# GLA body: PSUM placement of the per-head intra-tile score products and their masked copy to SBUF

A Trainium2 kernel in Tile, reviewed for correctness before it was run.

## The reference

~~~python
import math
import jax, jax.numpy as jnp
from jax import lax
import numpy as np
D_MODEL = 1024
BATCH = 1
SEQ = 1024
DEPTH = 2
MEM_LEN = 256
EPS = 1e-6
GLA_HEADS = 4
GLA_DV = 96
GLA_DK = 48
GLA_QK = GLA_HEADS * GLA_DK
GLA_WIDTH = GLA_HEADS * GLA_DV
GLA_GATE_RANK = 16
GLA_TAU = 16.0
GLA_CHUNK = 64
CONV_WIDTH = 256
CONV_K = 3
MLA_HEADS = 6
MLA_NOPE = 64
MLA_ROPE = 32
MLA_V = 64
MLA_Q_RANK = 256
MLA_KV_RANK = 256
MLA_WIDTH = MLA_HEADS * MLA_V
ROPE_BASE = 10000.0
Q_BLOCK = 128
D_MIX = GLA_WIDTH + CONV_WIDTH + MLA_WIDTH
MEM_HEADS = 4
MEM_HEAD_DIM = 128
MEM_INNER = MEM_HEADS * MEM_HEAD_DIM
IN_SPLITS = (GLA_QK, GLA_QK, GLA_WIDTH, GLA_GATE_RANK, GLA_WIDTH,
             CONV_WIDTH, CONV_WIDTH, CONV_WIDTH, CONV_WIDTH,
             MLA_Q_RANK, MLA_KV_RANK, MLA_ROPE, MLA_WIDTH)
IN_WIDTH = sum(IN_SPLITS)
kernel_name = 'hybrid_gla_shortconv_mla_memory_trunk'
def _split_points():
    pts, acc = [], 0
    for s in IN_SPLITS[:-1]:
        acc += s
        pts.append(acc)
    return pts
def rms_norm(x, g):
    xf = x.astype(jnp.float32)
    y = xf * lax.rsqrt(jnp.mean(xf * xf, axis=-1, keepdims=True) + EPS)
    return (y * g.astype(jnp.float32)).astype(x.dtype)
def rope_tables(positions):
    inv_freq = 1.0 / (ROPE_BASE ** (jnp.arange(0, MLA_ROPE, 2, dtype=jnp.float32) / MLA_ROPE))
    ang = positions.astype(jnp.float32)[..., None] * inv_freq
    return jnp.cos(ang), jnp.sin(ang)
def apply_rope(x, cos, sin):
    half = MLA_ROPE // 2
    xf = x.astype(jnp.float32)
    x1, x2 = xf[..., :half], xf[..., half:]
    c, s = cos[:, :, None, :], sin[:, :, None, :]
    return jnp.concatenate([x1 * c - x2 * s, x2 * c + x1 * s], axis=-1).astype(x.dtype)
def gla_chunked(q, k, v, log_a):
    B, S, H, dk = q.shape
    dv = v.shape[-1]
    C = GLA_CHUNK
    N = S // C
    def chunks(t):
        return t.astype(jnp.float32).reshape(B, N, C, H, t.shape[-1]).transpose(0, 3, 1, 2, 4)
    qf = chunks(q) * (dk ** -0.5)
    kf, vf, la = chunks(k), chunks(v), chunks(log_a)
    b = jnp.cumsum(la, axis=3)
    b_last = b[:, :, :, -1:, :]
    q_dec = qf * jnp.exp(b)
    k_inv = kf * jnp.exp(-b)
    k_end = kf * jnp.exp(b_last - b)
    mask = jnp.tril(jnp.ones((C, C), dtype=bool))
    A = jnp.einsum('bhncd,bhnjd->bhncj', q_dec, k_inv)
    A = jnp.where(mask, A, 0.0)
    o_intra = jnp.einsum('bhncj,bhnjv->bhncv', A, vf)
    U = jnp.einsum('bhncd,bhncv->bhndv', k_end, vf)
    decay = jnp.exp(b_last[:, :, :, 0, :])
    def step(state, inp):
        u, d = inp
        return d[..., None] * state + u, state
    init = jnp.zeros((B, H, dk, dv), jnp.float32)
    _, s_prev = lax.scan(step, init, (U.transpose(2, 0, 1, 3, 4), decay.transpose(2, 0, 1, 3)))
    s_prev = s_prev.transpose(1, 2, 0, 3, 4)
    o_inter = jnp.einsum('bhncd,bhndv->bhncv', q_dec, s_prev)
    o = o_intra + o_inter
    return o.transpose(0, 2, 3, 1, 4).reshape(B, S, H, dv)
def causal_attention_blocks(q, k, v, scale):
    B, S, H, D = q.shape
    Dv = v.shape[-1]
    nb = S // Q_BLOCK
    qb = q.reshape(B, nb, Q_BLOCK, H, D).transpose(1, 0, 2, 3, 4)
    key_pos = jnp.arange(S)
    def one_block(args):
        qblk, start = args
        s = jnp.einsum('bqhd,bkhd->bhqk', qblk, k).astype(jnp.float32) * scale
        qpos = start + jnp.arange(Q_BLOCK)
        allowed = key_pos[None, :] <= qpos[:, None]
        s = jnp.where(allowed, s, -1e30)
        p = jax.nn.softmax(s, axis=-1).astype(v.dtype)
        return jnp.einsum('bhqk,bkhd->bqhd', p, v)
    out = lax.map(one_block, (qb, jnp.arange(nb) * Q_BLOCK))
    return out.transpose(1, 0, 2, 3, 4).reshape(B, S, H, Dv)
def hybrid_mixer(xn, cos, sin, w_in, gla_w_gate, gla_b_gate, gla_norm, conv_w,
                 mla_q_norm, mla_w_uq, mla_kv_norm, mla_w_ukv, w_out):
    B, S, _ = xn.shape
    proj = xn @ w_in
    (gq, gk, gv, glr, ggate, cc, cb, ch, cgate,
     cq, ckv, kr, mgate) = jnp.split(proj, _split_points(), axis=-1)
    z = glr @ gla_w_gate + gla_b_gate
    log_a = (jax.nn.log_sigmoid(z.astype(jnp.float32)) / GLA_TAU).reshape(B, S, GLA_HEADS, GLA_DK)
    o_gla = gla_chunked(gq.reshape(B, S, GLA_HEADS, GLA_DK),
                        gk.reshape(B, S, GLA_HEADS, GLA_DK),
                        gv.reshape(B, S, GLA_HEADS, GLA_DV), log_a)
    o_gla = rms_norm(o_gla, gla_norm).astype(xn.dtype).reshape(B, S, GLA_WIDTH)
    o_gla = o_gla * jax.nn.silu(ggate)
    u = cc * ch
    conv = lax.conv_general_dilated(u, conv_w[:, None, :].astype(u.dtype), window_strides=(1,),
                                    padding=[(CONV_K - 1, 0)],
                                    dimension_numbers=('NWC', 'WIO', 'NWC'),
                                    feature_group_count=CONV_WIDTH)
    o_conv = cb * conv * jax.nn.silu(cgate)
    qh = (rms_norm(cq, mla_q_norm) @ mla_w_uq).reshape(B, S, MLA_HEADS, MLA_NOPE + MLA_ROPE)
    q_full = jnp.concatenate([qh[..., :MLA_NOPE], apply_rope(qh[..., MLA_NOPE:], cos, sin)], axis=-1)
    kvh = (rms_norm(ckv, mla_kv_norm) @ mla_w_ukv).reshape(B, S, MLA_HEADS, MLA_NOPE + MLA_V)
    k_rope = apply_rope(kr.reshape(B, S, 1, MLA_ROPE), cos, sin)
    k_full = jnp.concatenate([kvh[..., :MLA_NOPE],
                              jnp.broadcast_to(k_rope, (B, S, MLA_HEADS, MLA_ROPE))], axis=-1)
    v_mla = kvh[..., MLA_NOPE:]
    o_mla = causal_attention_blocks(q_full, k_full, v_mla, 1.0 / math.sqrt(MLA_NOPE + MLA_ROPE))
    o_mla = o_mla.reshape(B, S, MLA_WIDTH) * jax.nn.silu(mgate)
    return jnp.concatenate([o_gla, o_conv, o_mla], axis=-1) @ w_out
def memory_cross_attention(hn, mem, norm_mem, wq, wk, wv, wo):
    B, S, _ = hn.shape
    M = mem.shape[1]
    memn = rms_norm(mem, norm_mem)
    q = (hn @ wq).reshape(B, S, MEM_HEADS, MEM_HEAD_DIM)
    k = (memn @ wk).reshape(B, M, MEM_HEADS, MEM_HEAD_DIM)
    v = (memn @ wv).reshape(B, M, MEM_HEADS, MEM_HEAD_DIM)
    s = jnp.einsum('bshd,bmhd->bhsm', q, k).astype(jnp.float32) / math.sqrt(MEM_HEAD_DIM)
    p = jax.nn.softmax(s, axis=-1).astype(v.dtype)
    o = jnp.einsum('bhsm,bmhd->bshd', p, v).reshape(B, S, MEM_INNER)
    return o @ wo
def setup_inputs(seed: int = 0) -> dict:
    key = jax.random.key(seed)
    ks = jax.random.split(key, 24)
    f32 = jnp.float32
    def dense(k, fan_in, fan_out):
        return jax.random.normal(k, (DEPTH, fan_in, fan_out), f32) * (fan_in ** -0.5)
    def gain(k, n):
        return 1.0 + 0.02 * jax.random.normal(k, (DEPTH, n), f32)
    x = jax.random.normal(ks[0], (BATCH, SEQ, D_MODEL), f32)
    mem = jax.random.normal(ks[1], (BATCH, MEM_LEN, D_MODEL), f32)
    offset = jax.random.randint(ks[2], (BATCH, 1), 0, 1024, dtype=jnp.int32)
    positions = jnp.arange(SEQ, dtype=jnp.int32)[None, :] + offset
    return {
        'x': x,
        'mem': mem,
        'positions': positions,
        'norm_mix': gain(ks[3], D_MODEL),
        'w_in': dense(ks[4], D_MODEL, IN_WIDTH),
        'gla_w_gate': dense(ks[5], GLA_GATE_RANK, GLA_QK),
        'gla_b_gate': 0.02 * jax.random.normal(ks[6], (DEPTH, GLA_QK), f32),
        'gla_norm': gain(ks[7], GLA_DV),
        'conv_w': jax.random.normal(ks[8], (DEPTH, CONV_K, CONV_WIDTH), f32) * (CONV_K ** -0.5),
        'mla_q_norm': gain(ks[9], MLA_Q_RANK),
        'mla_w_uq': dense(ks[10], MLA_Q_RANK, MLA_HEADS * (MLA_NOPE + MLA_ROPE)),
        'mla_kv_norm': gain(ks[11], MLA_KV_RANK),
        'mla_w_ukv': dense(ks[12], MLA_KV_RANK, MLA_HEADS * (MLA_NOPE + MLA_V)),
        'w_out': dense(ks[13], D_MIX, D_MODEL),
        'norm_xattn': gain(ks[14], D_MODEL),
        'norm_mem': gain(ks[15], D_MODEL),
        'mem_wq': dense(ks[16], D_MODEL, MEM_INNER),
        'mem_wk': dense(ks[17], D_MODEL, MEM_INNER),
        'mem_wv': dense(ks[18], D_MODEL, MEM_INNER),
        'mem_wo': dense(ks[19], MEM_INNER, D_MODEL),
        'norm_final': 1.0 + 0.02 * jax.random.normal(ks[20], (D_MODEL,), f32),
    }
def reference(x, mem, positions, norm_mix, w_in, gla_w_gate, gla_b_gate, gla_norm, conv_w,
              mla_q_norm, mla_w_uq, mla_kv_norm, mla_w_ukv, w_out, norm_xattn, norm_mem,
              mem_wq, mem_wk, mem_wv, mem_wo, norm_final):
    cos, sin = rope_tables(positions)
    h = x
    for l in range(DEPTH):
        h = h + hybrid_mixer(rms_norm(h, norm_mix[l]), cos, sin, w_in[l], gla_w_gate[l],
                             gla_b_gate[l], gla_norm[l], conv_w[l], mla_q_norm[l], mla_w_uq[l],
                             mla_kv_norm[l], mla_w_ukv[l], w_out[l])
        h = h + memory_cross_attention(rms_norm(h, norm_xattn[l]), mem, norm_mem[l],
                                       mem_wq[l], mem_wk[l], mem_wv[l], mem_wo[l])
    return rms_norm(h, norm_final)
_drawn_inputs = setup_inputs
def setup_inputs(seed=0):
    import zlib
    import numpy as np
    out = dict(_drawn_inputs(seed))
    spreads = {}
    factors = {'gla_b_gate': 8.0,
     'gla_norm': 5.538,
     'mla_q_norm': 8.0,
     'mla_kv_norm': 8.0,
     'norm_xattn': 8.0,
     'norm_mem': 8.0,
     'norm_final': 2.95}
    for name, (base, spread) in spreads.items():
        noise = np.random.default_rng([zlib.crc32(name.encode()), seed]).standard_normal(out[name].shape)
        drawn = base * np.exp(spread * noise) if base else spread * noise
        out[name] = __import__('jax').numpy.asarray(drawn.astype(out[name].dtype))
    for name, factor in factors.items():
        out[name] = (out[name] * factor).astype(out[name].dtype)
    return out
~~~

## The kernel before

This version failed with a data race:

~~~text
PsumBankConflict: PSUM bank conflict (core 0): PE WRITE(at0_0_0_1113) and the earlier PE WRITE(at0_0_0_1113) both use PSUM bank 1, partitions 0-31, and nothing orders them: the earlier instruction is PE instruction #445 and engine PE is only synchronized with PE instructions through #423. PSUM collision: two Tensor Engine matmuls from different row tiles (stationary operands at SBUF partitions 0 and 64, tiling mode 64x128) write the same PSUM bank quadrant (partitions 0-127 and 0-127) without ordering. The PE array runs different row tiles of one tiling mode concurrently; on trn2 this is NRT error 1004 (PSUM_COLLISION) at 4 or more fp32 columns per matmul and silently wrong sums at 1-2 columns. Order the two with a semaphore wait, or put them on different banks. (neuron-cc's scheduler fences such pairs, in a pass concourse does not run; Tile serializes the accesses to each PSUM bank.)
Prior Instruction I-1114 :  PE Matmult out=[dt.float32@at0_0_0_1113_set:[[512, 128], [1, 128]]] in=[dt.float32@gq0_0_0_200_set:[[512, 64], [1, 128]], dt.float32@gk0_0_0_202_set:[[512, 64], [1, 128]]] start_tensor_calc=True stop_tensor_calc=True tile_size=(64, 128) tile_position=(0, 0) 
[cut]
~~~

Parts that the change does not touch are left out, as marked.

~~~python
import math
from contextlib import ExitStack, nullcontext
import numpy as np
import concourse.bass as bass
import concourse.tile as tile
from concourse import mybir
from concourse._compat import with_exitstack
F32 = mybir.dt.float32
F32R = mybir.dt.float32r
I32 = mybir.dt.int32
U32 = mybir.dt.uint32
AF = mybir.ActivationFunctionType
ALU = mybir.AluOpType
AX = mybir.AxisListType
P = 128
D = 1024
S = 1024
NT = S // P
KT = D // P
DEPTH = 2
MEM = 256
EPS = 1e-6
DK = 48
DV = 96
CH = 64
TAU = 16.0
HEADS = 6
MHEADS = 4
SCALE = 1.0 / math.sqrt(96)
XSCALE = 1.0 / math.sqrt(128)
NWIN = 25
NEG = -1e30
# ... lines 33 to 50 left out
BUFS = {"s": 59, "p": 9, "pt": 4, "tq": 1, "gt": 4}
BANKS = {"mm": 1, "S": 4, "t": 2, "v": 1}
PAIR = {
# ... lines 54 to 58 left out
ON_VECTOR = {
# ... lines 60 to 62 left out
class Trunk:
    def __init__(self, ctx, tc, A, depth=DEPTH, dbg=None):
# ... lines 65 to 69 left out
        self.cp = ctx.enter_context(tc.tile_pool(name="cp", bufs=1))
        self.sp = ctx.enter_context(tc.tile_pool(name="sp", bufs=1))
        self.wp = ctx.enter_context(tc.tile_pool(name="wp", bufs=1))
        self.mp = ctx.enter_context(tc.tile_pool(name="mp", bufs=1))
        self.dp = ctx.enter_context(tc.tile_pool(name="dp", bufs=1, space=bass.MemoryType.DRAM))
        self.pp = ctx.enter_context(tc.tile_pool(name="pp", bufs=1, space=bass.MemoryType.PSUM))
    def g(self, name, dtype=F32, tag="s", shape=None):
        return self.sp.tile(shape or [P, 512], dtype, tag=tag, bufs=BUFS[tag], name=name)
# ... lines 78 to 81 left out
    def psum(self, tag, name, shape=None):
        return self.pp.tile(shape or [P, 512], F32, tag=tag, bufs=BANKS[tag], name=name)
    def small(self, name, n=4):
        return self.mp.tile([P, n], F32, tag="small", bufs=16, name=name)
    def wraw(self, ap, shape, name):
        raw = self.wp.tile(shape, F32, tag="wr", bufs=2, name=name + "_r")
        self.nc.sync.dma_start(raw, ap)
        return raw
    def wsplit(self, raw, shape, name, eng=None, pin=False):
        hi = self.wp.tile(shape, F32R, tag="w", bufs=6, name=name + "_h")
        lo = self.wp.tile(shape, F32R, tag="w", bufs=6, name=name + "_l")
# ... lines 93 to 121 left out
    def setup(self):
# ... lines 123 to 127 left out
        self.ones = cp.tile([P, P], F32R, name="ones")
        nc.vector.tensor_copy(self.ones, one)
        self.eps = cp.tile([P, 1], F32, name="eps")
        nc.vector.memset(self.eps, EPS)
        self.gains = cp.tile([P, A["gains"].shape[1]], F32, name="gains")
        nc.sync.dma_start(self.gains, A["gains"])
        self.ngbias = cp.tile([P, 2 * DEPTH], F32, name="ngbias")
    def setup2(self):
        nc, A, cp = self.nc, self.A, self.cp
        self.ident = cp.tile([P, P], F32, name="ident")
        nc.sync.dma_start(self.ident, A["c_ident"])
        self.tri = cp.tile([P, P], F32, name="tri")
        nc.sync.dma_start(self.tri, A["c_tri"])
        self.gmask = cp.tile([P, P], F32, name="gmask")
        nc.sync.dma_start(self.gmask, A["c_gmask"])
        cm = self.g("cmaskr", tag="pt", shape=[P, 256])
        nc.sync.dma_start(cm, A["c_cmask"])
        self.cmask = cp.tile([P, 256], mybir.dt.bfloat16, name="cmask")
# ... lines 146 to 148 left out
        self.dup = cp.tile([P, P], F32R, name="dup")
# ... lines 150 to 154 left out
        for i in range(2):
            a = cp.tile([P, 2 * P], F32, name=f"atb{i}")
            nc.gpsimd.memset(a, 0.0)
            self.atb.append(a)
        self.atn = 0
        self.stb = [[cp.tile([P, 2 * DV], F32, name=f"stb{p}_{i}") for i in range(2)] for p in range(2)]
# ... lines 161 to 166 left out
    def rope_args(self):
        nc, A, cp = self.nc, self.A, self.cp
        self.te = cp.tile([P, S], F32, name="te")
        self.to = cp.tile([P, S], F32, name="to")
        posi = self.g("posi", I32, "p")
        for c in range(2):
            nc.sync.dma_start(
                posi[64 * c : 64 * c + 64], A["positions"][:, c * 512 : c * 512 + 512].broadcast_to([64, 512])
            )
        e = nc.vector
# ... lines 177 to 216 left out
    def norm_sums(self, hi, lo, out, n, name, scale, tag, pin=False):
        nc = self.nc
        ps = self.psum(tag, f"{name}_ms")
        for i, part in enumerate((hi, lo)):
            ins = nc.tensor.matmul(ps, self.ones, part, start=i == 0, stop=i == 1)
            if pin:
                self.pin(ins)
# ... lines 224 to 231 left out
    def absorb(self, m, ht, c, name, src=None, acc_eng=None, tag="pt"):
        nc = self.nc
        l, what = self.norm_of
        if c == 0:
            self.xn.append(([None, None], [None, None]))
            if m == 0:
                self.acc = self.g2(f"{name}_acc", tag="p")
# ... lines 239 to 252 left out
    def mm3(self, ps, a, b, first, last, **k):
        nc = self.nc
        nc.tensor.matmul(ps, a[0], b[0], start=first, stop=False, **k)
        nc.tensor.matmul(ps, a[0], b[1], start=False, stop=False, **k)
        self.last_mm = nc.tensor.matmul(ps, a[1], b[0], start=False, stop=last, **k).ins
    def proj(self, ps, w, xs, c):
        n = len(xs)
# ... lines 260 to 262 left out
    def prelude(self):
        nc, A = self.nc, self.A
        self.hd = [[self.dp.tile([P, 512], F32, name=f"hd{m}_{c}") for c in range(2)] for m in range(KT)]
# ... lines 266 to 289 left out
        self.wfirst = [
            [self.wp.tile([P, KT, P], F32R, tag="w", bufs=6, name=f"win0_{i}_{n}") for n in "hl"] for i in range(3)
# ... lines 292 to 299 left out
    def first_products(self):
# ... lines 301 to 322 left out
        def product(i, c, *ks):
            for k in ks:
                if k == 0:
                    pss[i][c] = self.psum(tags[i][c], f"{names[i]}_ps{c}")
                a = tuple(t[:, k] for t in self.wfirst[i])
                b = tuple(t[c] for t in self.x1[k])
                for n, (u, v) in enumerate(((0, 0), (0, 1), (1, 0))):
                    self.last_mm = self.pin(nc.tensor.matmul(
                        pss[i][c], a[u], b[v], start=k + n == 0, stop=(k, n) == (KT - 1, 2)
                    )).ins
# ... lines 333 to 367 left out
        for k in range(5):
            square(k, 1)
            product(0, 1, k)
            product(1, 1, k)
        self.norm_sums(nh, nl, self.R[0], D, "n1_0_0", None, "t", pin=True)
        for k in range(5, KT):
            square(k, 1)
# ... lines 375 to 379 left out
        q1 = self.in_q(0, 1, PAIR["q1"])
        self.apart = True
        with self.tc.issue_after(self.last_mm):
            next(q1)
        self.apart = False
        self.norm_sums(nh, nl, self.R[1], D, "n1_0_1", None, "t", pin=True)
        evict(1)
        run(q1)
    def mem_prelude(self):
        nc, A = self.nc, self.A
        self.memd = [self.dp.tile([P, 2, MEM], F32, name=f"memd{g}") for g in range(4)]
        ms = []
        for t in range(2):
# ... lines 393 to 401 left out
            for f in range(2):
                nc.vector.tensor_scalar(s[f], s[f], r[:, 0:1], None, op0=ALU.mult)
            ms.append(s)
            yield
        for g in range(4):
            ps = self.psum("t", f"memt_{g}")
            for j in range(2):
                k = 2 * g + j
                for t in range(2):
                    nc.tensor.transpose(
                        ps[:, j * MEM + t * P : j * MEM + (t + 1) * P],
                        ms[t][k // 4][:, (k % 4) * P : (k % 4 + 1) * P], self.ident,
# ... lines 414 to 418 left out
    def win(self, l, i, name, dst, tags=("mm", "S")):
        w = self.wtile(self.A["w_in"][l, i], f"win{l}_{i}", eng=self.pick("win", i))
        for c in range(2):
            ps = self.psum(tags[c], f"{name}_ps{c}")
            self.proj(ps, w, self.x1, c)
            if self.apart:
                yield
            self.last_evict = self.nc.vector.tensor_tensor(dst(c), ps, self.R[c], op=ALU.mult).ins
            yield
    def silu(self, g, name):
        nc = self.nc
        tmp = self.g(name, tag="gt")
        nc.scalar.activation(tmp, g, AF.Abs)
        nc.scalar.activation(tmp, tmp, AF.Exp, scale=-1.0)
        nc.scalar.activation(tmp, tmp, AF.Ln, bias=1.0)
        nc.vector.scalar_tensor_tensor(tmp, g, 0.0, tmp, op0=ALU.min, op1=ALU.subtract)
        nc.scalar.activation(tmp, tmp, AF.Exp)
        self.mul(nc.gpsimd, g, g, tmp)
    def gate(self, l, i, dram, name):
        gs = []
        def dst(c):
            gs.append(self.g(f"{name}_{c}", tag="gt"))
            return gs[-1]
        n = 0
        for _ in self.win(l, i, name, dst, PAIR[name[:2]]):
            self.silu(gs[n], f"{name}s_{n}")
            self.nc.sync.dma_start(dram[n], gs[n])
            n += 1
            yield
    def in_q(self, l, p, tags=("mm", "S")):
        self.gq[p] = self.g2(f"gq{l}_{p}")
        yield from self.win(l, 5 * p, f"gq{l}_{p}", lambda c: self.gq[p][c], tags)
    def in_k(self, l, p, tags=("mm", "S")):
        self.gk[p] = self.g2(f"gk{l}_{p}")
        yield from self.win(l, 5 * p + 1, f"gk{l}_{p}", lambda c: self.gk[p][c], tags)
    def in_v(self, l, f, tags=("mm", "S")):
        self.vf[f] = self.g2(f"vf{l}_{f}")
        yield from self.win(l, 2 + f, f"gv{l}_{f}", lambda c: self.vf[f][c], tags)
    def v_tokens(self, l):
        nc = self.nc
        for t in range(NT):
            ps = self.psum("t", f"gvt{l}_{t}")
            for f in range(3):
                nc.tensor.transpose(
                    ps[:, f * P : (f + 1) * P], self.vf[f][t // 4][:, (t % 4) * P : (t % 4 + 1) * P], self.ident
                )
            self.gv[t] = self.g(f"gv{l}_{t}", shape=[P, 384])
            nc.scalar.copy(self.gv[t], ps[:, :384])
            if t % 2 == 1:
                yield
    def gla_front(self, l, p):
        nc = self.nc
        bias = self.gain(l, "gbias", p)
        tot = self.mp.tile([P, 2 * NT], F32, tag="tot", bufs=2, name=f"tot{l}_{p}")
        dec = self.mp.tile([P, NT], F32, tag="dec", bufs=2, name=f"dec{l}_{p}")
        self.dec[p] = dec
        q = self.gq[p]
        for c in range(2):
            a = self.g(f"gla_a{l}_{p}_{c}", tag="p")
            b = self.g(f"gla_b{l}_{p}_{c}", tag="p")
            ps = self.psum("t", f"z{l}_{p}_{c}")
            nc.tensor.matmul(ps, self.wg[:, p, :], self.glr[c][0:80], start=True, stop=True)
            nc.scalar.activation(a, ps, AF.Abs, bias=bias)
            nc.scalar.activation(b, ps, AF.Relu, bias=self.ngbias[:, 2 * l + p : 2 * l + p + 1], scale=-1.0)
            nc.scalar.activation(a, a, AF.Exp, scale=-1.0)
            nc.scalar.activation(a, a, AF.Ln, bias=1.0)
            nc.gpsimd.tensor_tensor(b, b, a, op=ALU.add)
            for j in (0, 256):
                js = slice(j, j + 256)
                nc.vector.tensor_tensor_scan(a[:, js], self.cmask, b[:, js], 0.0, op0=ALU.mult, op1=ALU.add)
            tc8 = tot[:, 8 * c : 8 * c + 8]
            nc.vector.tensor_copy(tc8, a.rearrange("p (n c) -> p n c", c=CH)[:, :, CH - 1])
            first = a.rearrange("p (t n c) -> p t n c", n=2, c=CH)[:, :, 0]
            nc.vector.tensor_tensor(
                first, first, tc8.rearrange("p (t n) -> p t n", n=2)[:, :, 0:1].broadcast_to([P, 4, CH]),
                op=ALU.subtract,
            )
            yield
            nc.scalar.activation(b, a, AF.Exp, scale=-1.0 / TAU)
            nc.scalar.activation(a, a, AF.Exp, scale=1.0 / TAU)
            nc.vector.scalar_tensor_tensor(q[c], q[c], self.gain(l, "gqs", p), b, op0=ALU.mult, op1=ALU.mult)
            self.mul(nc.gpsimd, self.gk[p][c], self.gk[p][c], a)
            yield
        n = NT - 1
        ends = tot[:, 1 : 2 * n + 1].rearrange("p (t n) -> p t n", n=2)[:, :, 0]
        starts = tot[:, 2 : 2 * n + 2].rearrange("p (t n) -> p t n", n=2)[:, :, 0]
        nc.vector.tensor_tensor(dec[:, 0:n], ends, starts, op=ALU.add)
        nc.scalar.activation(dec[:, 0:n], dec[:, 0:n], AF.Exp, scale=-1.0 / TAU)
    def gla_start(self, l):
        nc = self.nc
        self.dec = [None, None]
        raw = self.g(f"wgr{l}", tag="pt", shape=[80, 2, P])
        nc.sync.dma_start(raw, self.A["w_gate"][l])
        self.wg = self.g(f"wg{l}", F32R, shape=[80, 2, P])
        nc.scalar.copy(self.wg, raw)
        self.sub(nc.vector, self.wg[64:80], raw[64:80], self.wg[64:80])
        self.glr = self.g2(f"glr{l}", F32R)
        for c in range(2):
            z, q = self.glr[c], self.gq[0][c]
            nc.scalar.copy(z[0:80], q[0:80])
            self.sub(nc.vector, z[32:48], q[0:16], z[0:16])
            nc.scalar.copy(z[64:80], q[0:16])
        self.kr = self.g2(f"kr{l}")
        for c in range(2):
            for dst, (q, r) in enumerate(((0, 64), (1, 0), (1, 0), (0, 64))):
                nc.sync.dma_start(self.kr[c][dst * 16 : dst * 16 + 16], self.gq[q][c][r : r + 16])
    def gla_body(self, l, p):
        nc = self.nc
        q, k, dec = self.gq[p], self.gk[p], self.dec[p]
        Q = None
        st = None
        for t in range(NT):
            c = t // 4
            ts = slice((t % 4) * P, (t % 4 + 1) * P)
            if t % 4 == 0:
                ps = self.psum("t", f"kTps{l}_{p}_{t}")
                for j in range(4):
                    nc.tensor.transpose(ps[:, j * P : (j + 1) * P], k[c][:, j * P : (j + 1) * P], self.ident)
                kT = self.g(f"kT{l}_{p}_{t}", shape=[P, 4, P])
                nc.scalar.copy(kT, ps.rearrange("p (j c) -> p j c", j=4))
            gv = self.gv[t]
            pair = slice(2 * p * DV, 2 * (p + 1) * DV)
            at = self.psum("S", f"at{l}_{p}_{t}")
            for h in range(2):
                hs = slice(64 * h, 64 * h + 64)
                nc.tensor.matmul(at[:, h * P : (h + 1) * P], k[c][hs, ts], q[c][hs, ts], start=True, stop=True)
            ab = self.atb[self.atn % 2]
            self.atn += 1
            nc.vector.copy_predicated(
                ab.rearrange("p (h c) -> p h c", h=2),
                self.gmask.bitcast(U32).rearrange("p (o c) -> p o c", o=1).broadcast_to([P, 2, P]),
                at[:, : 2 * P].rearrange("p (h c) -> p h c", h=2),
            )
            if t % 2 == 0:
                osb = self.g(f"osb{l}_{p}_{t}", tag="p", shape=[P, 2, 192])
            o = self.psum("v", f"o{l}_{p}_{t}")
            for h in range(2):
                oc = slice(h * DV, (h + 1) * DV)
                nc.tensor.matmul(
                    o[:, oc], ab[:, h * P : (h + 1) * P], gv[:, (2 * p + h) * DV : (2 * p + h + 1) * DV],
                    start=True, stop=st is None, skip_group_check=True,
                )
            if st is not None:
                nc.tensor.matmul(o[:, 0:192], q[c][:, ts], st, start=False, stop=True, skip_group_check=True)
            if t < NT - 1:
                u = self.psum("S", f"up{l}_{p}_{t}")
                nc.tensor.matmul(u[:, 0:192], kT[:, t % 4, :], gv[:, pair], start=True, stop=True)
                if Q is None:
                    Q = self.mp.tile([P, 192], F32, tag="Q", bufs=2, name=f"Q{l}_{p}")
                    nc.vector.tensor_copy(Q, u[:, 0:192])
                else:
                    nc.vector.scalar_tensor_tensor(
                        Q, Q, dec[:, t - 1 : t], u[:, 0:192], op0=ALU.mult, op1=ALU.add
                    )
                st = self.stb[p][t % 2]
                for h in range(2):
                    hs, hd = slice(64 * h, 64 * h + 64), slice(h * DV, (h + 1) * DV)
                    nc.scalar.activation(st[hs, hd], Q[hs, hd], AF.Copy, scale=dec[hs, t : t + 1])
            nc.scalar.copy(osb[:, t % 2, :], o[:, 0:192])
            if t % 2 == 1:
                sq = self.g(f"osq{l}_{p}_{t}", tag="p", shape=[P, 2, 192])
                self.mul(nc.gpsimd, sq, osb, osb)
                ms = self.small(f"oms{l}_{p}_{t}", 4)
                nc.vector.tensor_reduce(ms, sq.rearrange("p t (h d) -> p (t h) d", d=DV), axis=AX.X, op=ALU.add)
                nc.scalar.activation(ms, ms, AF.Ln, scale=1.0 / DV, bias=self.eps)
                nc.scalar.activation(ms, ms, AF.Exp, scale=-0.5)
                for j in range(2):
                    tt = t - 1 + j
                    ov = self.gv[tt][:, 192 * p : 192 * p + 192]
                    nc.vector.tensor_tensor(
                        ov.rearrange("p (h d) -> p h d", d=DV), osb[:, j].rearrange("p (h d) -> p h d", d=DV),
                        ms[:, 2 * j : 2 * j + 2].rearrange("p (a o) -> p a o", o=1).broadcast_to([P, 2, DV]),
                        op=ALU.mult,
                    )
                    nc.sync.dma_start(self.god[tt][:, 192 * p : 192 * p + 192], ov)
                yield
    def gla_mix(self, l):
        nc = self.nc
        for j in range(2):
            hi, lo = self.parts(f"mix{l}_{3 + j}")
            for c in range(2):
                self.split(hi[c], lo[c], self.cy[j][c], eng=self.pick("conv", 2 * j + c))
            self.mix[3 + j] = (hi, lo)
            yield
        for c in range(2):
            go = []
            for j in range(4):
                go.append(self.g(f"go{l}_{c}_{j}", shape=[P, 384]))
                nc.sync.dma_start(go[j], self.god[4 * c + j])
            for f in range(3):
                if c == 0:
                    self.mix[f] = self.parts(f"mix{l}_{f}")
                hi, lo = self.mix[f]
                gt = self.g(f"ggl{l}_{f}_{c}", tag="p")
                nc.sync.dma_start(gt, self.ggd[f][c])
                ps = self.psum("t", f"gmps{l}_{f}_{c}")
                for j in range(4):
                    nc.tensor.transpose(ps[:, j * P : (j + 1) * P], go[j][:, f * P : (f + 1) * P], self.ident)
                nc.vector.scalar_tensor_tensor(gt, ps, self.gain(l, "gnorm", f), gt, op0=ALU.mult, op1=ALU.mult)
                self.split(hi[c], lo[c], gt, eng=self.pick("gla", f + c))
                yield
    def conv(self, l, j):
        nc = self.nc
        base = 10 + 4 * j
        tags = PAIR[f"conv{j}"]
        u = self.g2(f"cc{l}_{j}")
        y = self.g2(f"cy{l}_{j}")
        self.cy[j] = y
        yield from self.win(l, base, f"cc{l}_{j}", lambda c: u[c], tags)
        tmp = {}
        def dst(name):
            def f(c):
                tmp[c] = self.g(f"{name}{l}_{j}_{c}", tag="pt")
                return tmp[c]
            return f
        w = [self.gain(l, "conv", 2 * k + j) for k in range(3)]
        c = 0
        for _ in self.win(l, base + 1, f"ch{l}_{j}", dst("ch"), tags):
            self.mul(nc.gpsimd, u[c], u[c], tmp[c])
            nc.scalar.activation(y[c], u[c], AF.Copy, scale=w[2])
            for s in (1, 2):
                nc.vector.scalar_tensor_tensor(
                    y[c][:, s:], u[c][:, : 512 - s], w[2 - s], y[c][:, s:], op0=ALU.mult, op1=ALU.add
                )
                if c == 1:
                    nc.vector.scalar_tensor_tensor(
                        y[1][:, :s], u[0][:, 512 - s :], w[2 - s], y[1][:, :s], op0=ALU.mult, op1=ALU.add
                    )
            c += 1
            yield
        c = 0
        for _ in self.win(l, base + 3, f"cg{l}_{j}", dst("cg"), tags):
            self.silu(tmp[c], f"cgs{l}_{j}_{c}")
            self.mul(nc.gpsimd, y[c], y[c], tmp[c])
            c += 1
            yield
        c = 0
        for _ in self.win(l, base + 2, f"cb{l}_{j}", dst("cb"), tags):
            self.mul(nc.gpsimd, y[c], y[c], tmp[c])
            c += 1
            yield
    def latent(self, l, what, base):
        nc = self.nc
        raw = [self.g2(f"{what}{l}_{i}") for i in range(2)]
        acc = self.g2(f"{what}acc{l}", tag="pt")
        for i in range(2):
            c = 0
            for _ in self.win(l, base + i, f"{what}{l}_{i}", lambda c: raw[i][c], PAIR[f"lat{i}"]):
# ... lines 667 to 683 left out
    def krope(self, l):
        nc = self.nc
        for c in range(2):
            kr = self.kr[c]
            cs = slice(c * 512, c * 512 + 512)
            nc.vector.tensor_tensor(kr[0:64], kr[0:64], self.to[0:64, cs], op=ALU.mult)
            ps = self.psum("t", f"yps{l}_{c}")
            parts = self.g(f"krp{l}_{c}", F32R, "pt")
            nc.scalar.copy(parts[0:64], kr[0:64])
            self.sub(nc.vector, parts[64:128], kr[0:64], parts[0:64])
            nc.tensor.matmul(ps, self.dup, parts, start=True, stop=True)
            yh = self.g(f"yh{l}_{c}", F32R, "pt")
            yl = self.g(f"yl{l}_{c}", F32R, "pt")
# ... lines 697 to 706 left out
    def mla_v(self, l):
# ... lines 708 to 710 left out
        for t in range(NT):
            ts = slice((t % 4) * P, (t % 4 + 1) * P)
            ps = self.psum(("mm", "v", "S")[t % 3], f"Vps{l}_{t}")
            for k in range(2):
                a = tuple(x[t // 4][:, ts] for x in self.ckv[k])
                self.mm3(ps[:, :384], a, wv(k, 0, 384), k == 0, k == 1)
            self.V.append(self.g(f"V{l}_{t}", shape=[P, 384]))
            nc.scalar.copy(self.V[t], ps[:, :384])
            yield
    def mla_k(self, l, p):
        nc = self.nc
        ks = [self.parts(f"k{l}_{2 * p + h}") for h in range(2)]
        for c in range(2):
            ps = self.psum("v" if p else "S", f"kps{l}_{p}_{c}")
            self.proj(ps, lambda k: self.wkn(k, p * P, (p + 1) * P), self.ckv, c)
            for h in range(2):
                hs = slice(64 * h, 64 * h + 64)
                kh, kl = ks[h]
                nc.scalar.activation(kh[c][hs], ps[hs], AF.Copy, scale=SCALE)
                nc.vector.scalar_tensor_tensor(
                    kl[c][hs], ps[hs], SCALE, kh[c][hs].bitcast(F32), op0=ALU.mult, op1=ALU.subtract
                )
                ys = slice(64 - 64 * h, 128 - 64 * h)
# ... lines 734 to 737 left out
    def mla_q(self, l, h):
# ... lines 739 to 746 left out
        for c in range(2):
            cs = slice(c * 512, c * 512 + 512)
            ps = self.psum("v" if c and h in (3, 5) else "S", f"qps{l}_{h}_{c}")
            self.proj(ps, lambda k: w(k, j * P, (j + 1) * P), self.cq, c)
            tq = self.g(f"tq{l}_{h}_{c}", tag="tq")
# ... lines 752 to 754 left out
    def mla_rows(self, l, h, ip):
# ... lines 756 to 758 left out
        for i in (2 * ip, 2 * ip + 1):
# ... lines 760 to 765 left out
            for b in range(nb):
                w = min(512, width - b * 512)
                ps = self.psum("S", f"s{l}_{h}_{i}_{b}")
                self.mm3(ps[:, :w], a, (kp[0][b][:, :w], kp[1][b][:, :w]), True, True)
                if b == nb - 1:
                    nc.vector.tensor_tensor(ps[:, w - P : w], ps[:, w - P : w], self.tri, op=ALU.add)
                nc.vector.tensor_reduce(nm[:, b : b + 1], ps[:, :w], axis=AX.X, op=ALU.max, negate=True)
                sps.append((ps, w))
            sm = self.small(f"sm{l}_{h}_{i}", 2)
            if nb == 2:
                nc.vector.tensor_tensor(nm[:, 0:1], nm[:, 0:1], nm[:, 1:2], op=ALU.min)
            pr = []
            for b, (ps, w) in enumerate(sps):
                x = self.g(f"p{l}_{h}_{i}_{b}", tag="p")
                nc.scalar.activation(x[:, :w], ps[:, :w], AF.Exp, bias=nm[:, 0:1], accum_out=sm[:, b : b + 1])
                pr.append(x)
            if nb == 2:
                nc.vector.tensor_tensor(sm[:, 0:1], sm[:, 0:1], sm[:, 1:2], op=ALU.add)
            nc.vector.reciprocal(sm[:, 0:1], sm[:, 0:1])
            for b, (ps, w) in enumerate(sps):
                nc.gpsimd.tensor_scalar(
                    pr[b][:, :w], pr[b][:, :w], sm[:, 0:1], 1.0, op0=ALU.mult, op1=ALU.mult
                )
            prob.append(pr)
            yield
        self.prob[(h, ip)] = prob
    def mla_tail(self, l, h, ip):
# ... lines 793 to 796 left out
        if hh == 0:
            self.av = self.psum("v" if ip % 2 == 0 else "mm", f"av{l}_{p}_{ip}")
        ac = hh * 256
        av = self.av[:, ac : ac + 256]
        own = slice(64 * hh, 64 * hh + 64)
        other = slice(64 - 64 * hh, 128 - 64 * hh)
        for g in range(nk // 2):
            ps = self.psum("t", f"pt{l}_{h}_{ip}_{g}")
            last = g == nk // 2 - 1
            for j in range(2):
                kt = 2 * g + j
                for qi in range(2):
                    if last and j == 1 and qi == 0:
                        continue
                    o = 256 if last and j == 1 else j * 256 + qi * P
                    nc.tensor.transpose(
                        ps[:, o : o + P],
                        prob[qi][kt // 4][:, (kt % 4) * P : (kt % 4 + 1) * P],
# ... lines 815 to 822 left out
            for j in range(2):
                kt = 2 * g + j
                q0 = P if (last and j == 1) else 0
                nc.tensor.matmul(
                    av[own if j == 0 else other, q0:256], self.V[kt][:, 64 * h : 64 * h + 64],
                    pt[:, j * 256 : j * 256 + 256 - q0],
                    start=(g == 0), stop=last, skip_group_check=True,
                )
            yield
        if hh == 0:
            self.tq = self.mp.tile([P, 256], F32, tag="avt", bufs=2, name=f"avt{l}_{p}_{ip}")
# ... lines 834 to 891 left out
    def out_tile(self, m, w, xs, name, tags):
        nc = self.nc
        hr = self.res_in(m, name + "r")
        for c in range(2):
            ps = self.psum(tags[c], f"{name}_ps{m}_{c}")
            self.proj(ps, w, xs, c)
            nc.vector.tensor_tensor(hr[c], ps, hr[c], op=ALU.add)
# ... lines 899 to 905 left out
    def mem_kv(self, l):
        nc = self.nc
        ng = []
        for g in range(4):
# ... lines 910 to 913 left out
            for j in range(2):
                k = 2 * g + j
                self.split(hi[:, j], lo[:, j], mt[:, j], self.gain(l, "mem", k), eng=nc.gpsimd)
                ng.append((hi[:, j], lo[:, j]))
        yield
        self.mk, self.mv = [], []
        for h in range(MHEADS):
            w = self.wtile(self.A["w_mem"][l, h], f"wk{l}_{h}", eng=self.pick("wk", h))
            ps = self.psum(PAIR["mk"][h % 2], f"mkps{l}_{h}")
            for k in range(KT):
                self.mm3(ps[:, :MEM], w(k), ng[k], k == 0, k == KT - 1)
            mk = self.g(f"mk{l}_{h}", F32R, shape=[P, 2, MEM])
            self.split(mk[:, 0], mk[:, 1], ps[:, :MEM])
            self.mk.append((mk[:, 0], mk[:, 1]))
            yield
        pss = [self.psum(PAIR["mv"][t], f"mvps{l}_{t}") for t in range(2)]
        for g in range(4):
            w = self.wtile(self.A["w_mem"][l, 4 + g], f"wvm{l}_{g}", k=2, eng=self.pick("wv", g))
            for t in range(2):
                ts = slice(t * P, (t + 1) * P)
                for j in range(2):
                    k = 2 * g + j
                    self.mm3(pss[t], (ng[k][0][:, ts], ng[k][1][:, ts]), w(j), k == 0, k == KT - 1)
            yield
        for t in range(2):
            mv = (self.g(f"mvh{l}_{t}", F32R), self.g(f"mvl{l}_{t}", F32R))
            self.split(mv[0], mv[1], pss[t])
            self.mv.append(mv)
        yield
    def x_q(self, l, h, norm=None):
# ... lines 944 to 948 left out
        def proj(c):
            pss[c] = self.psum(PAIR["xq" if h else "xq0"][c], f"xqps{l}_{h}_{c}")
            self.proj(pss[c], w, self.x2, c)
        if norm is not None:
# ... lines 953 to 963 left out
    def x_rows(self, l, h, c, tp):
        nc = self.nc
        qp = self.xq[h]
        ps = self.psum("S", f"xs{l}_{h}_{c}_{tp}")
        for j in range(2):
            qs = slice((tp * 2 + j) * P, (tp * 2 + j + 1) * P)
            self.mm3(ps[:, j * MEM : (j + 1) * MEM], (qp[0][c][:, qs], qp[1][c][:, qs]), self.mk[h], True, True)
        nm = self.small(f"xnm{l}_{h}_{c}_{tp}", 2)
        sm = self.small(f"xsm{l}_{h}_{c}_{tp}", 2)
        nc.vector.tensor_reduce(nm, ps.rearrange("p (j m) -> p j m", j=2), axis=AX.X, op=ALU.max, negate=True)
        pr = self.g(f"xp{l}_{h}_{c}_{tp}", tag="p", shape=[P, 2, MEM])
        for j in range(2):
# ... lines 976 to 983 left out
    def x_tail(self, l, h, c, tp):
        nc = self.nc
        pr = self.prob.pop((h, c, tp))
        pt = self.psum("t", f"xpt{l}_{h}_{c}_{tp}")
        for kt in range(2):
            for j in range(2):
                nc.tensor.transpose(
                    pt[:, kt * 256 + j * P : kt * 256 + j * P + P], pr[:, j, kt * P : (kt + 1) * P], self.ident
                )
# ... lines 993 to 995 left out
        if tp == 0:
            self.av = self.psum("v", f"xav{l}_{h}_{c}")
        hs = slice(h * P, (h + 1) * P)
        for kt in range(2):
            ks = slice(kt * 256, kt * 256 + 256)
            self.mm3(
                self.av[:, tp * 256 : tp * 256 + 256], (self.mv[kt][0][:, hs], self.mv[kt][1][:, hs]),
                (ph[:, ks], pl[:, ks]), kt == 0, kt == 1, skip_group_check=True,
            )
        if tp == 1:
# ... lines 1006 to 1033 left out
    def x_final(self, l, out):
        nc = self.nc
        nf = self.g2("nf")
        for c in range(2):
            nc.sync.dma_start(nf[c], self.A["norm_final"][:, c * 512 : c * 512 + 512].broadcast_to([P, 512]))
        hs = []
        for m in range(KT):
            s = self.g2(f"hf{m}")
            for c in range(2):
                nc.sync.dma_start(s[c], self.hd[m][c])
            hs.append(s)
        w = []
        for nh in range(2):
            for g in range(2):
# ... lines 1048 to 1051 left out
                for j in range(2):
# ... lines 1053 to 1055 left out
                    self.split(hi, lo, raw, eng=nc.gpsimd)
                    w.append((hi, lo))
        yield
        for t in range(NT):
            c = t // 4
            ts = slice((t % 4) * P, (t % 4 + 1) * P)
            r = self.small(f"fr{t}", 2)
            pss = [self.psum(PAIR["fin"][nh] if t % 3 == 2 else "S", f"fps{t}_{nh}") for nh in range(2)]
            for nh, ps in enumerate(pss):
                for j in range(4):
                    nc.tensor.matmul(
                        ps[:, j * P : (j + 1) * P], hs[nh * 4 + j][c][:, ts], self.ident, is_transpose=True,
                        start=(j == 0), stop=False, skip_group_check=True,
                    )
            for ks in (range(3), range(3, 4)) if t == 0 else (range(4),):
                for nh, ps in enumerate(pss):
                    for k in ks:
                        a = tuple(x[c][:, ts] for x in self.ot[k])
                        self.mm3(ps, a, w[nh * 4 + k], False, k == 3, skip_group_check=True)
                if t == 0 and ks[0] == 0:
                    yield
# ... lines 1077 to 1094 left out
    def dram(self, name, n, shape):
        return [self.dp.tile(shape, F32, name=f"{name}{i}") for i in range(n)]
# ... lines 1097 to 1106 left out
    def layers(self, out):
        for l in range(self.depth):
# ... lines 1109 to 1118 left out
            else:
# ... lines 1120 to 1124 left out
                q1 = self.in_q(l, 1, PAIR["q1"])
                self.apart = True
                next(head[0])
                next(head[1])
# ... lines 1129 to 1218 left out
GOFF, NGAIN = _gain_layout()
def _reduction():
    def pieces(c, bits, count):
        out = []
        for i in range(count - 1):
            e = math.floor(math.log2(c)) - bits + 1
            p = math.floor(c / 2.0**e) * 2.0**e
            out.append(p)
            c -= p
        out.append(float(np.float32(c)))
        return out
    from fractions import Fraction
    two_pi_hi = 2 * math.pi
    steps = []
    big = two_pi_hi * 4096
    steps.append((float(np.float32(1 / big)), pieces(big, 6, 7)))
    steps.append((float(np.float32(1 / two_pi_hi)), pieces(two_pi_hi, 11, 4)))
    return steps
RED = _reduction()
def _columns():
# ... lines 1239 to 1249 left out
    for p in range(2):
        for w in ("gq", "gk"):
            cols = []
            for h in (2 * p, 2 * p + 1):
                cols += slots.get((w, h), z16) + o[w][h * DK : (h + 1) * DK]
            tiles.append(cols)
        if p == 0:
            tiles += [o["gv"][j * P : (j + 1) * P] for j in range(3)]
    tiles += [o["ggate"][j * P : (j + 1) * P] for j in range(3)]
    for j in range(2):
        for w in ("cc", "ch", "cb", "cgate"):
            tiles.append(o[w][j * P : (j + 1) * P])
    for w in ("cq", "ckv", "mgate"):
        for j in range(len(o[w]) // P):
            tiles.append(o[w][j * P : (j + 1) * P])
    return tiles
def _take(w, cols):
# ... lines 1267 to 1273 left out
def layout(i):
# ... lines 1275 to 1284 left out
    for l in range(DEPTH):
# ... lines 1286 to 1291 left out
        v = [h * 128 + 64 + d for h in range(HEADS) for d in range(64)]
        lat.append(
            np.stack([_ktile(uq[l][:, q[:384]]), _ktile(uq[l][:, q[384:]]), _ktile(ukv[l][:, kn]), _ktile(ukv[l][:, v])])
        )
# ... lines 1296 to 1299 left out
    for l in range(DEPTH):
# ... lines 1301 to 1304 left out
        if l < DEPTH - 1:
            for m in range(0, KT, 2):
                b.append(np.concatenate([_ktile(w[:, (m + j) * P : (m + j + 1) * P]) for j in range(2)], axis=1))
        else:
            for nh in range(2):
                for g in range(2):
                    b.append(_ktile(w[g * 256 : (g + 1) * 256, nh * 512 : (nh + 1) * 512]))
        mem.append(np.stack(b))
    a["w_mem"] = np.stack(mem)
    wg = f("gla_w_gate")
# ... lines 1315 to 1367 left out
def kernel(**inputs):
# ... lines 1369 to 1372 left out
    for name, v in layout(inputs).items():
        arrays[f"in_{name}"] = v
        A[name] = nc.dram_tensor(f"in_{name}", v.shape, mybir.dt.from_np(v.dtype), kind="ExternalInput").ap()
    out = nc.dram_tensor("out_0", (S, D), F32, kind="ExternalOutput").ap()
    with tile.TileContext(nc, schedule_with_timeline_sim=True) as tc:
        tile_trunk(tc, A, out)
    r = run_bass_kernel_spmd(nc, [arrays], core_ids=[0])
    return r.results[0]["out_0"].reshape(1, S, D)
~~~

## The change

The two heads of a GLA pair sit at SBUF partitions 0-63 and 64-127, so their score matmuls run as different row tiles of the PE array. The previous version put both results in one PSUM bank, which the race detector refused. This version gives each head its own bank from the "S" tag and copies each result under the causal mask into its half of the shared `ab` buffer. The output, state-update and normalization steps stay as they were.

~~~diff
--- before.py
+++ after.py
@@ -537,19 +537,17 @@
                 kT = self.g(f"kT{l}_{p}_{t}", shape=[P, 4, P])
                 nc.scalar.copy(kT, ps.rearrange("p (j c) -> p j c", j=4))
             gv = self.gv[t]
             pair = slice(2 * p * DV, 2 * (p + 1) * DV)
-            at = self.psum("S", f"at{l}_{p}_{t}")
+            ats = []
             for h in range(2):
                 hs = slice(64 * h, 64 * h + 64)
-                nc.tensor.matmul(at[:, h * P : (h + 1) * P], k[c][hs, ts], q[c][hs, ts], start=True, stop=True)
+                ats.append(self.psum("S", f"at{l}_{p}_{t}_{h}"))
+                nc.tensor.matmul(ats[h][:, 0:P], k[c][hs, ts], q[c][hs, ts], start=True, stop=True)
             ab = self.atb[self.atn % 2]
             self.atn += 1
-            nc.vector.copy_predicated(
-                ab.rearrange("p (h c) -> p h c", h=2),
-                self.gmask.bitcast(U32).rearrange("p (o c) -> p o c", o=1).broadcast_to([P, 2, P]),
-                at[:, : 2 * P].rearrange("p (h c) -> p h c", h=2),
-            )
+            for h in range(2):
+                nc.vector.copy_predicated(ab[:, h * P : (h + 1) * P], self.gmask.bitcast(U32), ats[h][:, 0:P])
             if t % 2 == 0:
                 osb = self.g(f"osb{l}_{p}_{t}", tag="p", shape=[P, 2, 192])
             o = self.psum("v", f"o{l}_{p}_{t}")
             for h in range(2):
~~~

## The check

The check is the build for the chip, then a run in the instruction-level simulator with its race detector on. The run must end, and the outputs must be finite and agree with the reference within bounds. The ways it can end:

A. it passes
B. a data race: two accesses to the same memory (SBUF, PSUM or DRAM) that nothing orders, a PSUM bank conflict among them
C. a semaphore race: a wait that different increments can meet, or an increment or clear that is not ordered with a wait and can change what the wait sees
D. deadlock or hang: instructions wait on each other for ever, whether the build finds the cycle, the simulator stops, or the run times out
E. NaN or inf turns up in an output or on the way
F. wrong values: finite, but they differ from the reference by more than the check allows
G. a read of memory that was never written or still holds another tile's data, or an access out of bounds
H. the build refuses the kernel: no space, an operand or instruction that the hardware rules do not allow, or a check of the builder such as low-precision accumulation
I. the chip stops the program with an error

## The review, before the run

**Score banks (the changed part).** Each head takes its own tile: `ats.append(self.psum("S", f"at{l}_{p}_{t}_{h}"))`. PSUM tiles are padded to a bank, so the (0,0) and (64,0) row tiles now write different banks. A later tile in the same slot waits for the release of the earlier one. That release depends on the `copy_predicated` that read it, which in turn waited for the matmul. PE→DVE→PE therefore orders every reuse, including a row-64 matmul landing where a row-0 matmul had been. The reported conflict is closed.

**Other row tiles.** In the visible code only these products contract over 64 rows.
- The gate product contracts over 80 rows; `kT`, `ab`, `st` and `V` use 128.
- `mla_tail` selects output partitions (column tiles), which may share a bank.

**Slots.** "S" has 4 banks. One trip now takes three (at_0, at_1, up) instead of two. Each is freed by a DVE op that needs nothing later: of the "S" tiles, the h=0 copy needs only at_0, and Q's update needs only `u`. No S tile of this body is held across its `yield`. Safe.

**Masked copy.** `ab[:, h * P : (h + 1) * P]`, the mask and `ats[h][:, 0:P]` are all [128,128]. The data is the only PSUM input. `atb` is zeroed once and the mask is constant, so masked-out positions stay zero through reuse. Only the written columns 0:128 of each score bank are read. Reuse of `ab` after two trips is a WAR dependency that Tile tracks on a persistent tile.

**Decay algebra.** The first chunk is shifted by its total, so both chunks refer to the middle of the 128-token tile. `dec[t]` covers the second chunk of t plus the first chunk of t+1. `Q*dec[t]` is the state that tile t+1 needs. `st` has two buffers per pair and is block diagonal. Correct.

**Output bank `o` (least trusted).** For t ≥ 1 three matmuls write one bank:
1. h=0, columns 0:96, `start=True`. It clears the bank's written-bits and sets bits 0:96.
2. h=1, columns 96:192, `start=True`. It clears the bits of the whole bank again, then sets only 96:192.
3. `nc.tensor.matmul(o[:, 0:192], q[c][:, ts], st, start=False, stop=True, ...)`. Columns 96:192 accumulate. Columns 0:96 have clear bits, so they are overwritten.

The Trainium skill's "PSUM — Partial Sum Buffer" page states this rule: a start flag clears the bits over the full 2 KiB bank in the quadrants written, and a later non-start matmul overwrites where the bit is clear. All outputs here span 128 partitions, so no quadrant escapes. `skip_group_check=True` silences the group check that could have objected. Data dependencies keep the third matmul last, so no legal schedule avoids the loss.

The first head of each pair (heads 0 and 2) therefore keeps only `q @ st` for t = 1..7, which is 896 of 1024 tokens. It loses the whole contribution of its own 128-token tile. RMS normalization and the 5.5× gain on `gla_norm` keep that error at order one in the mixer input, in both layers. Every value is finite and was written, so neither NaN nor an unwritten read results.

`x_final` follows the bank-wide rule: four transposes share a bank with `start=(j == 0)`, and accumulation follows. If start cleared only the addressed columns, that code would depend on stale bits. The two places cannot easily both be right.

The earlier run stopped at the score matmuls of trip t=0, so it gives no evidence about the three-matmul sequence, which starts at t=1.

**Remaining doubt.** Some helper lines are not visible, and another unseen row-tile pair could still raise a conflict.

A 0.19, B 0.05, C 0.01, D 0.03, E 0.01, F 0.67, G 0.01, H 0.02, I 0.01

Forecast: F

## The result

The version gave wrong values.

~~~text
output 0 (1, 1024, 1024): relative error 1.112e+00 (under 2e-2 is asked for); farthest at (0, 307, 179): 8.515535354614258 for -10.49777603149414
~~~

## The repair

A later version passed the same check. Against the failing version:

~~~diff
--- before.py
+++ after.py
@@ -548,19 +548,19 @@
             for h in range(2):
                 nc.vector.copy_predicated(ab[:, h * P : (h + 1) * P], self.gmask.bitcast(U32), ats[h][:, 0:P])
             if t % 2 == 0:
                 osb = self.g(f"osb{l}_{p}_{t}", tag="p", shape=[P, 2, 192])
             o = self.psum("v", f"o{l}_{p}_{t}")
             for h in range(2):
                 oc = slice(h * DV, (h + 1) * DV)
                 nc.tensor.matmul(
                     o[:, oc], ab[:, h * P : (h + 1) * P], gv[:, (2 * p + h) * DV : (2 * p + h + 1) * DV],
-                    start=True, stop=st is None, skip_group_check=True,
+                    start=h == 0, stop=st is None, skip_group_check=True,
                 )
             if st is not None:
                 nc.tensor.matmul(o[:, 0:192], q[c][:, ts], st, start=False, stop=True, skip_group_check=True)
             if t < NT - 1:
                 u = self.psum("S", f"up{l}_{p}_{t}")
                 nc.tensor.matmul(u[:, 0:192], kT[:, t % 4, :], gv[:, pair], start=True, stop=True)
                 if Q is None:
                     Q = self.mp.tile([P, 192], F32, tag="Q", bufs=2, name=f"Q{l}_{p}")
                     nc.vector.tensor_copy(Q, u[:, 0:192])
~~~

## Why

**The fault.** It sits in lines the change did not touch. For every tile, `gla_body` issues two products into one PSUM bank, each with `start=True, stop=st is None`. From t=1 on, where `st` exists, a third follows: `nc.tensor.matmul(o[:, 0:192], q[c][:, ts], st, start=False, stop=True, skip_group_check=True)`.

A start flag clears the written-bits of the whole 2 KiB bank in the quadrants the matmul writes, and it clears bits, not data. The Trainium skill's "PSUM — Partial Sum Buffer" page states this. It adds that a matmul without the flag adds where the bit is set and overwrites where it is clear. Here `o` spans 128 partitions, so all four quadrants are involved.

For one tile with t ≥ 1:

1. The h=0 product writes columns 0:96. Its start clears the bank's bits, then sets bits 0:96.
2. The h=1 product writes columns 96:192. Its start clears the bank's bits again, those of 0:96 included, then sets only 96:192. The data in 0:96 is still there.
3. The state product covers 0:192 without start. It adds in columns 96:192 and overwrites columns 0:96.

The first head of each pair thus loses its whole intra-tile term and keeps only `q @ st`. That happens in seven of the eight tiles, for both pairs and both layers. At t=0 there is no third matmul. Step 2 disturbs only the bits, so both heads are copied out correctly.

All values involved are finite and were written, so the only symptom is the comparison: relative error 1.112e+00 against 2e-2. The farthest row, 307, lies in tile 2 (307 // 128). It is a token whose tile takes the third matmul. The output column, 179, says nothing about the head, since `w_out` mixes all of them.

The fault was already in the version before the change. That run stopped at a conflict over `at0_0_0_1113`, the score tile of l=0, p=0, t=0. No comparison was reached, so that run could not expose the fault.

**The repair.** The one changed line is `start=h == 0, stop=st is None, skip_group_check=True,`. Only the h=0 product now clears the bank. The h=1 product finds bits 96:192 clear, so it overwrites them and sets them without touching bits 0:96. The state product then finds all 192 columns set and adds everywhere. At t=0 the h=1 product also overwrites, because h=0 has just cleared its bits.

This cures the arithmetic. No check is relaxed: `skip_group_check=True` stood there before and stays. The repair relies on h=0 running before h=1, which is the code order on one engine and into one bank.

The separate score banks have nothing to do with the wrong values. The repaired version keeps them and passes, so they did close the earlier bank conflict.

**Not settled.** No intermediate `o` was printed, so the loss in columns 0:96 is derived rather than observed. Whether the group check would have refused the old flags without `skip_group_check=True` is not run.

## On a chip

Yes, a trn2 chip would give wrong numbers too, with no error raised. The Trainium skill's "PSUM — Partial Sum Buffer" page reports as measured that a second start in the same bank and quadrant makes the first group's next non-start matmul overwrite its partial sum. No chip run of this kernel is shown.

## The review in hindsight

The review named the cause and the right letter. The deciding step was following the written-bits through the three matmuls on `o`, in lines outside the diff: "It clears the bits of the whole bank again, then sets only 96:192", and then "Columns 0:96 have clear bits, so they are overwritten."

Two supports made this firmer. The use of `start=(j == 0)` in `x_final` showed the bank-wide rule applied elsewhere in the same kernel. The tile name in the earlier message placed that stop at t=0, before the three-matmul sequence first runs at t=1, so the earlier run could not vouch for it.

It also judged the score banks safe, and the passing version keeps them. The count of 896 affected tokens fits row 307 as the farthest element. The review did not point out that rows 0 to 127 should stay correct, which would have been a sharp prediction to check.

## What to carry to other kernels

When several matmuls write different columns of one PSUM bank and a later one accumulates over them all, track the written-bits matmul by matmul: of these matmuls, only the first issued into a given bank and quadrant may carry the start flag. Pay special attention where `skip_group_check=True` appears, since the loss is finite and raises no error. When a change clears an early stop such as a bank conflict, read the code behind that stop as unproven, including lines the change leaves alone.
